# A change to a kernel

A Trainium2 kernel in raw Bass. Each change is traced through the code before it is run; then its result is given, and at the end why.

## The inputs

From the reference program:

~~~python
D_MODEL = 1024
BATCH = 1
SEQ = 512
DEPTH = 2
HGRN_HEADS = 4
HGRN_DK = D_MODEL // (2 * HGRN_HEADS)
HGRN_DV = D_MODEL // (2 * HGRN_HEADS)
RET_HEADS = 4
RET_DK = D_MODEL // (2 * RET_HEADS)
RET_DV = D_MODEL // (2 * RET_HEADS)
LIN_CHUNK = 64
EVEN_COLS = [HGRN_HEADS * HGRN_DK, HGRN_HEADS * HGRN_DK, HGRN_HEADS * HGRN_DV, HGRN_HEADS * HGRN_DV,
             RET_HEADS * RET_DK, RET_HEADS * RET_DK, RET_HEADS * RET_DV, RET_HEADS * RET_DV]
EVEN_MIX_OUT = HGRN_HEADS * HGRN_DV + RET_HEADS * RET_DV
NSA_HD = 64
NSA_HEADS = D_MODEL // NSA_HD
NSA_KV_GROUPS = 2
CMP_BLOCK = 32
CMP_STRIDE = 16
SLC_BLOCK = 64
SLC_TOPN = 16
WINDOW = 512
Q_BLOCK = 128
KVW = NSA_KV_GROUPS * NSA_HD
ODD_COLS = [NSA_HEADS * NSA_HD, KVW, KVW, KVW, KVW, KVW, KVW, 3 * NSA_HEADS]
FFN_HIDDEN = ((8 * D_MODEL // 3 + 255) // 256) * 256
N_EVEN = (DEPTH + 1) // 2
N_ODD = DEPTH // 2
RMS_EPS = 1e-6
NEG_INF = -1e30
FORCE_SCORE = 1e9
GRID_W = 64
CTX_LEN = 256
HEAD_DIM = 64
def setup_inputs(seed=0):
    out = dict(first_inputs(seed))
    for name, value in second_inputs(seed + 1).items():
        if name != "x":
            out[name + "_2"] = value
    return out
def setup_inputs(seed=0):
    import zlib
    import numpy as np
    out = dict(_drawn_inputs(seed))
    spreads = {}
    factors = {'ffn_norm': 2.9,
     'final_norm': 2.957,
     'hgrn_lower_bounds': 8.0,
     'hgrn_out_norm': 5.912,
     'ret_out_norm': 5.916,
     'cmp_pos_k': 64.0,
     'ctx_2': 4.413,
     'ada_b_2': 2.771,
     'diff_lambda_2': 8.0,
     'diff_subln_g_2': 64.0,
     'q_norm_g_2': 39.863,
     'k_norm_g_2': 34.915,
     'conv_b_2': 23.494,
     'cmp_pos_v': 7.491,
     'cmp_w1_k': 4.456,
     'cmp_w2_k': 4.784}
    for name, (base, spread) in spreads.items():
        noise = np.random.default_rng([zlib.crc32(name.encode()), seed]).standard_normal(out[name].shape)
        drawn = base * np.exp(spread * noise) if base else spread * noise
        out[name] = __import__('jax').numpy.asarray(drawn.astype(out[name].dtype))
    for name, factor in factors.items():
        out[name] = (out[name] * factor).astype(out[name].dtype)
    return out
~~~

## The kernel

This version passes the check below. Parts that the changes do not touch are left out, as marked.

~~~python
from contextlib import ExitStack
import numpy as np
import concourse.bass as bass
from concourse import mybir
F32 = mybir.dt.float32
F32R = mybir.dt.float32r
U32 = mybir.dt.uint32
ACT = mybir.ActivationFunctionType
ALU = mybir.AluOpType
AX = mybir.AxisListType
P = 128
T = 512
TT = T // P
D = 1024
KT = D // P
CTX = 256
NK = CTX + T
# ... lines 18 to 23 left out
EPS = 1e-6
# ... lines 25 to 73 left out
for _name, _n in [("ident", P), ("ones", P), ("half_ones", P), ("eps", 1)]:
# ... lines 75 to 82 left out
def counts_before(step):
    at, before = 0, {}
    for name, _ in PLAN:
        before[name] = at
        at += step(name)
# ... lines 88 to 90 left out
G_BEFORE = counts_before(lambda n: 8 if n in ("mix_in", "nsa_in", "attn_in", "conv_in") else 0)
# ... lines 92 to 99 left out
ATT_JOBS = 32
# ... lines 101 to 105 left out
ROPE_AT = {4: (0,), 5: (1,), 6: (2,), 7: (3,), 11: (4,), 12: (5, 6), 13: (7, 8), 14: (9, 10), 15: (11, 12)}
SWAP_HALVES = [*range(16, 32), *range(16)]
V_BANK = (6, 4, 6, 6, 6)
TURNS = [[j] if j < 16 else [16 + 2 * (j - 16), 17 + 2 * (j - 16)] for j in range(ATT_JOBS)]
N_TURNS = 48
def out_tile(t):
    return t // 4 if t < 16 else 4 + (t - 16) // 8
O_READY_AT = {(4 * (u + 1) if u < 4 else 17 + 8 * (u - 3)): (u, (4 * (u + 1) if u < 4 else 16 + 8 * (u - 3)) - 1)
              for u in range(7)}
def row(ap):
    return ap.rearrange("p (a n) -> p a n", a=1)
def program(nc, dram, out):
    with ExitStack() as ctx:
        def sem(name):
# ... lines 120 to 131 left out
        def overlay(prefix, items, start=0):
            at, made = ARENA + start, {}
            for name, shape in items:
                made[name] = nc.alloc_sbuf_tensor_at(prefix + name, shape, F32, offset=at)
                at += size_of(shape)
            assert at <= LIMIT, (prefix, at - LIMIT)
# ... lines 138 to 140 left out
        H_AT = cursor[0]
        h_hi, h_lo = sb("h_hi", [P, KT, T], F32R), sb("h_lo", [P, KT, T], F32R)
        G_HI_AT = cursor[0]
        g_hi = sb("g_hi", [P, KT, T], F32R)
        G_LO_AT = cursor[0]
        g_lo = sb("g_lo", [P, KT, T], F32R)
# ... lines 147 to 156 left out
        ARENA = cursor[0]
        banks = ctx.enter_context(nc.psum_tensor("banks", [P, 8, T], F32))
        psum = [banks[:, b, :] for b in range(8)]
        def table(name, rows=P, cols=P):
            return tab[0:rows, TAB[name]:TAB[name] + cols]
        ident, ones, half_ones = (table(n) for n in ("ident", "ones", "half_ones"))
        eps = table("eps", cols=1)
# ... lines 164 to 168 left out
        N = overlay("norm_", norm_items + centred_items)
        F = overlay("ffn_", [("act", [P, 2, T]), ("hid", [P, 2, T])])
        def place(prefix, at, items):
            made = {}
            for name, shape, dt in items:
                made[name] = nc.alloc_sbuf_tensor_at(prefix + name, shape, dt, offset=at)
                at += size_of(shape)
            return made, at
# ... lines 177 to 193 left out
        S, end = place("nsa_", ARENA, [
            ("qs", [P, NSA_HEADS, T], F32R), ("ks", [P, 2, 2, 2, T], F32R), ("tmp", [P, 2, T], F32),
            ("raw", [P, 2, T], F32), ("r2", [P, 2, 2, T], F32), ("flat", [P, 2, CMP_STRIDE, 2, NC], F32),
            ("v", [P, 2, TT, 2, NSA_D], F32), ("vz", [P, 4, 2, NSA_D], F32), ("kc", [P, 2, 2, NCP], F32R),
            ("gates", [P, TT, 48], F32), ("hid_k", [NSA_D, 2 * NC], F32), ("hid_v", [NSA_D, 2, 4, NCP], F32),
            ("cm", [P, 16], F32), ("cr", [P, 16], F32), ("nm", [P, 2, 2], F32), ("sum", [P, 2, 2], F32),
            ("r", [P, 2, 2], F32), ("pt", [P, 2, 2, T], F32)])
        ROW_SCALE_AT = (LIMIT - 4 * T) // 64 * 64
        assert end <= ROW_SCALE_AT, end - ROW_SCALE_AT
        row_scale = nc.alloc_sbuf_tensor_at("row_scale", [P, T], F32, offset=ROW_SCALE_AT)[:]
        S2, end = place("nsa2_", ARENA + 4 * T * (NSA_HEADS + 8 + 2 + 2),
                        [("pct", [P, 4, TT, P], F32), ("pc", [P, 2, 16, NCP], F32)])
        assert end <= ARENA + 4 * T * (NSA_HEADS + 8 + 2 + 2 + 4) + size_of([P, 2, CMP_STRIDE, 2, NC])
        S3, end = place("nsa3_", H_AT, [("e", [P, 3, 2, T], F32), ("pt", [P, 2, 2, T], F32), ("bias", [P, 4, T], F32)])
        assert end <= G_HI_AT
        S4, end = place("nsa4_", G_HI_AT, [("w1", [P, 2, CMP_STRIDE, NSA_D], F32), ("gw", [P, KT, P], F32),
                                           ("small", [P, 2 * T // 2], F32), ("dist", [P, T], F32)])
        assert end <= G_LO_AT
        S5, end = place("nsa5_", G_LO_AT, [("gw_hi", [P, KT, P], F32R), ("gw_lo", [P, KT, P], F32R),
# ... lines 213 to 223 left out
        c_row = place("rows_", ARENA + 28 * 4 * T, [("c", [P, 2, D], F32)])[0]["c"]
        W4, _ = place("more_", ROW_SCALE_AT - 4 * 4 * D, [(f"w_{part}{s}", [P, KT, P], F32R) for s in (2, 3)
# ... lines 226 to 228 left out
        keep = [("aq", [P, 4, T]), ("bq", [P, 4, T]), ("ak", [P, 4, NK]), ("bk", [P, 2, NK]),
                ("av", [P, KEY_TILES, T]), ("bv", [P, KEY_TILES, P]), ("ao", [P, 4, T]), ("lam", [P, 4]),
                ("nm", [P, 2, 2]), ("sum", [P, 2, 2]), ("r", [P, 2, 2])]
        B2 = overlay("attn_", keep)
        ATT_HIGH = sum(size_of(shape) for _, shape in keep)
        B3 = overlay("attn1_", [("ctx", [P, KT, CTX]), ("avt", [P, 4, NK]), ("bvt", [P, NK]), ("bkt", [P, NK]),
                                ("rope", [P, 2, T]), ("sq", [P, NK]), ("rstd", [P, NK])], ATT_HIGH)
        B4, end = place("attn2_", H_AT, [("e", [P, 3, 2, NK], F32), ("comb", [P, 2, NK], F32), ("pt", [P, 2, NK], F32)])
# ... lines 237 to 244 stand in the diff
        w_hi_done, w_lo_done = sem("w_hi_done"), sem("w_lo_done")
        unit_done = sem("unit_done")
        bank_free = [sem(f"bank_free{s}") for s in range(2)]
        vec_in, tab_in, x_in = sem("vec_in"), sem("tab_in"), [sem(f"x_in{q}") for q in range(4)]
# ... lines 249 to 261 left out
        hid_done, hid_hi, g_ready = sem("hid_done"), sem("hid_hi"), sem("g_ready")
# ... lines 263 to 279 left out
        a_s, a_max, a_exp, a_p, a_t, a_tk, a_o, a_hi = (sem(n) for n in ("a_s", "a_max", "a_exp", "a_p", "a_t",
                                                                        "a_tk", "a_o", "a_hi"))
# ... lines 282 to 285 left out
        f_sq, f_stat, f_ln, f_root, f_o, f_hi = (sem(n) for n in ("f_sq", "f_stat", "f_ln", "f_root", "f_o", "f_hi"))
# ... lines 287 to 309 left out
        def level_parts(e):
            B = 1 << (e - 1)
            return halves(A["cum"], B), halves(A["d"][e % 2], B), halves(A["q"], B), halves(A["k"], B)
        def rope_raw(kind, m):
            return {"aq": B2["aq"][:, m, :], "ak": B2["ak"][:, m, :], "bq": B2["bq"][:, m, :],
                    "bk": B3["bkt"][:]}[kind]
        token_r = aux[:, 56:60]
        def half_cols(half):
            return slice(T // 2 * half, T // 2 * half + T // 2)
        def half_count(r, half):
            return 2 * r - 3 + half
        def halves_before(r, half, step):
            return step * (2 * (r - 4) + half)
        def centred_before(r, half, step):
# ... lines 324 to 335 left out
        def rope_scale(u):
            return B2["ao"][:, u, :] if u < 4 else B2["bk"][:, 0, :]
# ... lines 338 to 341 left out
        def taken(kind, m):
            u = ATT_UNITS.index((kind, m))
            return bank_free[u % 2], PAIR0["attn_in"] + u // 2 + 1
        block = ctx.enter_context(nc.Block())
        @block.sync
        def _(sp):
# ... lines 348 to 360 left out
            for half in range(2):
                for c in range(4):
                    sp.wait_ge(x_new, 4 * KT + KT * half + 2 * c + 2)
                    sp.dma_start(out[2 * c * P:(2 * c + 2) * P, half_cols(half)].rearrange("(k p) t -> p k t", p=P),
                                 x[:, 2 * c:2 * c + 2, half_cols(half)]).then_inc(out_done, 16)
            sp.wait_ge(out_done, 16 * KT)
        @block.gpsimd
        def _(pool):
# ... lines 369 to 407 left out
            def nsa_side():
                p0 = PAIR0["nsa_in"]
                def add_positions(kv):
                    pool.wait_ge(nsa_in, 64)
                    pool.wait_ge(bank_free[kv], p0 + 2)
                    for g in range(2):
                        src = S["r2"][:, kv, g, :].rearrange("p (i c) -> p c i", c=CMP_STRIDE)[:, :, 0:NC]
                        pos = cmp_pos[:, kv, :].rearrange("p (c o) -> p c o", o=1).broadcast_to([P, CMP_STRIDE, NC])
                        pool.tensor_tensor(S["flat"][:, kv, :, g, :], src, pos, ALU.add).then_inc(flat_done, 1)
                def cut_maximum(b):
# ... lines 418 to 420 left out
                    pool.tensor_tensor(pc, pc, cm, ALU.subtract).then_inc(c_sub, 1)
# ... lines 422 to 434 left out
                        pool.tensor_scalar(S3["bias"][:, h % 4, :], dist, -SLOPES[h], None, ALU.mult)\
# ... lines 436 to 451 left out
            def decay(e):
# ... lines 453 to 464 left out
                else:
                    if e == 8:
                        pool.wait_ge(adj_done, 1)
                    cc, dd, fwd, _ = chunk_parts(e)
# ... lines 469 to 494 left out
            for n, (kind, m) in enumerate(ROPE_TILES):
# ... lines 496 to 499 left out
                if kind[0] == "b":
                    pool.wait_ge(rope_n, NORM_TILES.index((kind, m)) + 1)
# ... lines 502 to 514 left out
        def _(act):
# ... lines 516 to 522 left out
            def split_hi(i, s):
# ... lines 524 to 526 left out
                act.activation(w_hi[s][:], w_raw[s][:], ACT.Copy).then_inc(w_hi_done, 1)
            def split_hi_to(slot, i, s, done):
                act.wait_ge(w_loaded[s], 16 * i + 16)
                act.wait_ge(unit_done, done)
                act.activation(w_hi[slot][:], w_raw[s][:], ACT.Copy).then_inc(w_hi_done, 1)
# ... lines 532 to 546 left out
            def pairs(name, body, first=0, count=None):
                p0 = PAIR0[name] + first
                p1 = PAIR0[name] + PAIRS[name] if count is None else p0 + count
                if p0 == 0:
                    for s in range(2):
                        split_next(0, s)
                        body(0, s, s)
                    p0 = 1
                tail = p1 - 1 == LAST_PAIR
                with act.Fori(p0, p1 - tail) as i:
                    for s in range(2):
                        split_next(i, s)
                        if s == 0:
                            load_ada(name, i, first)
                        body(i, s, 2 * (i - PAIR0[name]) + s)
                if tail:
                    for s in range(2):
                        split_next(LAST_PAIR, s)
                        body(LAST_PAIR, s, 2 * (LAST_PAIR - PAIR0[name]) + s)
# ... lines 566 to 569 left out
            def squares(r):
                def body(i, s, m):
# ... lines 572 to 575 left out
                    act.activation(N["sq"][:, bass.ds(m, 1), :], (N["xc"] if r > 4 else x)[:, bass.ds(m, 1), :],
                                   ACT.Square).then_inc(sq_done, 1)
                return body
            def scaled_squares(r, gain):
                def body(i, s, m):
                    act.wait_ge(bank_free[s], i + 1)
                    xm = x[:, bass.ds(m, 1), :]
                    act.activation(h_hi[:, bass.ds(m, 1), :], xm, ACT.Copy,
                                   scale=vec[:, bass.ds(VEC[gain] + m, 1)]).then_inc(y_hi, 1)
                    act.activation(N["sq"][:, bass.ds(m, 1), :], xm, ACT.Square).then_inc(sq_done, 1)
# ... lines 586 to 616 left out
            def root(r):
                act.wait_ge(stat_done, r + 1)
                act.activation(token_r if r < 4 else N["r"][:], psum[2][:, 0:TT], ACT.Sqrt, bias=eps,
                               scale=1.0 / D).then_inc(root_done, 1)
            def head_squares(n):
                o, osq, _ = head(n)
                act.wait_ge(o_sum, n + 1)
                act.activation(o, psum[2 + n % 4], ACT.Copy).then_inc(o_sq, 1)
                act.activation(osq, psum[2 + n % 4], ACT.Square).then_inc(o_sq, 1)
            def head_roots(first):
                for n in range(first, first + 4):
                    act.wait_ge(o_stat, n + 1)
                    act.activation(head(n)[1], psum[2 + n % 4], ACT.Ln, bias=eps, scale=1.0 / P).then_inc(o_ln, 1)
                act.wait_ge(o_ln, first + 4)
                for n in range(first, first + 4):
                    act.activation(head(n)[1], head(n)[1], ACT.Exp, scale=-0.5).then_inc(o_root, 1)
            def head_high(n):
                act.wait_ge(o_done, n + 1)
                act.activation(g_hi[:, n, :], A["o"][:, n % 2, :], ACT.Copy).then_inc(o_hi, 1)
            def first_high(k):
                act.wait_ge(x_in[k // 2], 16)
                act.activation(h_hi[:, k, :], x[:, k, :], ACT.Copy, scale=v("mix0", k)).then_inc(y_hi, 1)
            def first_square(k):
                act.activation(N["sq"][:, k, :], x[:, k, :], ACT.Square).then_inc(sq_done, 1)
# ... lines 641 to 643 left out
            def exponentials_of(e):
                act.wait_ge(lv_d0, e)
                act.wait_ge(lv_d1, e)
                act.activation(A["d"][e % 2][:], A["d"][e % 2][:], ACT.Exp).then_inc(lv_e, 1)
# ... lines 648 to 670 left out
            for u in range(1, MIX_UNITS):
# ... lines 672 to 678 left out
                if u == 4:
                    act.wait_ge(hg_k, 4)
                    act.activation(A["cum"][:], A["cum"][:], ACT.Ln).then_inc(hg_log, 1)
# ... lines 682 to 749 left out
            act.activation(S5["gw_hi"][:], S4["gw"][:], ACT.Copy).then_inc(gw_hi, 1)
            def keys_high(b):
                act.wait_ge(bank_free[b], p0 + 3)
                for g in range(2):
                    for half in range(2):
                        act.activation(S["ks"][64 * half:64 * half + 64, b, 0, g, :],
                                       S["tmp"][64 * g:64 * g + 64, b, :], ACT.Copy).then_inc(k_hi, 1)
            def queries_high(m):
                act.wait_ge(bank_free[m % 2], p0 + 4 + m // 2)
                for half in range(2):
                    rows = slice(64 * half, 64 * half + 64)
                    act.activation(S["qs"][rows, 2 * m + half, :], S["tmp"][rows, m % 2, :], ACT.Copy).then_inc(q_hi, 1)
            def cmp_exponentials(b):
                act.wait_ge(c_sub, b + 1)
                act.activation(S2["pc"][:, b % 2], S2["pc"][:, b % 2], ACT.Exp).then_inc(c_exp, 1)
# ... lines 765 to 768 left out
            for u in range(2, 14):
# ... lines 770 to 786 left out
                if u == 7:
                    act.wait_ge(cmp_out, 1)
                    act.activation(S["kc"][:, 0, :, 0:NC], psum[6][:, 0:2 * NC].rearrange("p (g n) -> p g n", g=2),
                                   ACT.Copy).then_inc(kc_hi, 1)
# ... lines 791 to 796 left out
            for j in range(NSA_JOBS + 2):
# ... lines 798 to 802 left out
                if j > 1:
                    i = j - 2
                    W = P * ((i // 2) % TT + 1)
                    for b in range(2):
# ... lines 807 to 809 left out
                        act.activation(turned_probs(i)[:, b, 0:W], psum[6 + b][:, 0:W], ACT.Copy).then_inc(n_tk, 1)
# ... lines 811 to 819 left out
                if j > 1:
                    i = j - 2
                    if i % 8 == 2 and i > 8:
                        m = i // 8 - 1
                        act.wait_ge(n_o, 8 * (m + 1))
                        act.activation(g_hi[:, m, :], psum[m % 2], ACT.Copy).then_inc(n_hi, 1)
            act.wait_ge(n_o, NSA_JOBS)
            act.activation(g_hi[:, 7, :], psum[1], ACT.Copy).then_inc(n_hi, 1)
# ... lines 828 to 844 left out
            def close_halves(name, r, body):
# ... lines 846 to 857 left out
                def root_half(half):
                    if r > 4:
                        act.wait_ge(var_done, centred_before(r, half, 1) + 1)
                        variances, scale = N["st"][:, 8 * half + 4:8 * half + 6], 1.0
                    else:
                        act.wait_ge(stat_done, half_count(r, half))
                        variances, scale = stat_half(half)[:, 0:2], 1.0 / D
                    act.activation(N["r"][:, 2 * half:2 * half + 2], variances, ACT.Sqrt, bias=eps, scale=scale)\
                       .then_inc(root_done, 1)
                def chunk(half, c):
# ... lines 868 to 870 left out
                    for k in range(2 * c, 2 * c + 2):
                        if more:
                            act.activation(N["sq"][:, k, cols], y[:, k, cols], ACT.Identity,
                                           scale=ln_cols[:, 32 + factor(r, k):33 + factor(r, k)],
                                           bias=modulation(r, k)[1]).then_inc(h_mod, 1)
                        else:
                            act.activation(x[:, k, cols], N["y"][:, k, cols], ACT.Identity, scale=v("ln_g", 24 + k),
                                           bias=v("ln_b", 24 + k)).then_inc(x_new, 1)
                    if more:
                        act.wait_ge(h_mod, halves_before(r, half, KT) + 2 * c + 2)
                        act.activation(h_hi[:, two, cols], N["sq"][:, two, cols], ACT.Copy).then_inc(y_hi, 1)
# ... lines 882 to 911 left out
            def settle(r, k):
                j = 8 * (r - 5) + k
                act.activation(x[:, bass.ds(k, 1), :], N["y"][:, bass.ds(k, 1), :], ACT.Identity,
                               scale=ln_cols[:, bass.ds(j, 1)], bias=aux[:, bass.ds(j, 1)]).then_inc(x_new, 1)
# ... lines 916 to 925 left out
            def settle_first(i, s, m):
                act.activation(x[:, bass.ds(m, 1), :], N["xc"][:, bass.ds(m, 1), :], ACT.Copy,
                               scale=ln_cols[:, bass.ds(24 + m, 1)]).then_inc(x_new, 1)
# ... lines 929 to 932 left out
            for k in range(KT):
                act.wait_ge(ctx_h, k + 1)
                act.activation(g_hi[:, k, 0:CTX], B3["ctx"][:, k, :], ACT.Copy).then_inc(c_hi, 1)
# ... lines 936 to 942 left out
            def logarithms(us):
                act.wait_ge(x_new, KT)
                for u in us:
                    act.wait_ge(rope_st, u + 1)
                    act.activation(rope_scale(u), rope_sums(u), ACT.Ln, bias=eps, scale=1.0 / 64).then_inc(rope_ln, 1)
            def inverse_roots(us):
                act.wait_ge(rope_ln, us[-1] + 1)
                for u in us:
                    act.activation(rope_scale(u), rope_scale(u), ACT.Exp, scale=-0.5).then_inc(rope_root, 1)
            def copy_keys(n):
                g, half = n // 2, n % 2
                act.wait_ge(rope_done, len(ROPE_TILES))
                act.activation(B2["bk"][64 * half:64 * half + 64, g, :], B3["bkt"][64 * g:64 * g + 64, :], ACT.Copy)\
                   .then_inc(bk_copied, 1)
            for u in range(2, 18):
# ... lines 958 to 964 left out
                if u == 6:
                    act.wait_ge(lam_sum, 1)
                    act.activation(B2["lam"][:, 0:2], psum[7][:, 0:2], ACT.Exp).then_inc(lam_exp, 1)
# ... lines 968 to 975 left out
            def exponentials(j, b):
                act.wait_ge(a_max, 2 * j + b + 1)
                src = banks[:, 2 + 2 * b:4 + 2 * b, :].rearrange("p a t -> p (a t)")[:, 0:NK]
                act.activation(B4["e"][:, j % 3, b, :], src, ACT.Exp, bias=B2["nm"][:, j % 2, b:b + 1],
                               accum_out=B2["sum"][:, j % 2, b:b + 1]).then_inc(a_exp, 1)
            def copy_lot(t):
# ... lines 982 to 985 left out
                    act.wait_ge(a_o, t - 3)
                act.activation(probs(t), turned, ACT.Copy).then_inc(a_tk, 1)
                if O_READY_AT.get(t) is not None:
                    u, last = O_READY_AT[t]
# ... lines 990 to 995 stand in the diff
                    copy_keys(j - 4)
                if len(lots) > 1:
                    copy_lot(lots[0])
                    lots = lots[1:]
                if j < ATT_JOBS:
                    if j > 1:
                        act.wait_ge(a_p, TURNS[j - 2][-1] + 1)
                    if j > 2:
# ... lines 1004 to 1024 stand in the diff
                for g in range(4):
                    name = f"mlp{layer}_up{g}"
                    def hidden(i, s, m, base=HIDDEN_BEFORE[name]):
                        act.wait_ge(unit_done, 2 * i + s + 1)
                        act.activation(F["act"][:, s, :], psum[s], ACT.Relu).then_inc(bank_free[s], 1)
                        act.wait_ge(hid_done, base + m + 1)
                        act.activation(g_hi[:, bass.ds(m, 1), :], row(F["hid"][:, s, :]), ACT.Copy).then_inc(hid_hi, 1)
                    if g == 0:
# ... lines 1033 to 1041 left out
                        pairs(name, body, 2 - layer)
                    else:
                        pairs(name, hidden)
                    if g < 3:
                        pairs(f"mlp{layer}_down{g}", nothing)
# ... lines 1047 to 1049 left out
            def take_c(i, s, m):
                if s == 0:
                    act.wait_ge(unit_done, 2 * i + 1)
                    act.activation(C["c"][:], psum[0], ACT.Copy).then_inc(bank_free[0], 1)
                else:
                    act.wait_ge(bank_free[1], i + 1)
            def gated(i, s, m):
                k = m - 16
                act.wait_ge(hid_done, HIDDEN_BEFORE["conv_in"] + k + 1)
                act.activation(g_hi[:, bass.ds(k, 1), :], row(C["hid"][:, s, :]), ACT.Copy).then_inc(hid_hi, 1)
# ... lines 1060 to 1066 left out
        def _(dve):
# ... lines 1068 to 1098 left out
            def pairs(name, body, first=0, count=None):
                p0 = PAIR0[name] + first
                p1 = PAIR0[name] + PAIRS[name] if count is None else p0 + count
                if p0 == 0:
                    for s in range(2):
                        split_next(0, s)
                        body(0, s, s)
                    p0 = 1
                tail = p1 - 1 == LAST_PAIR
                with dve.Fori(p0, p1 - tail) as i:
                    for s in range(2):
                        split_next(i, s)
                        if s:
                            take_ada(name, i, first)
                        body(i, s, 2 * (i - PAIR0[name]) + s)
                if tail:
                    for s in range(2):
                        split_next(LAST_PAIR, s)
                        body(LAST_PAIR, s, 2 * (LAST_PAIR - PAIR0[name]) + s)
            def nothing(i, s, m):
                pass
            def close_sums(r):
# ... lines 1121 to 1123 left out
                dve.tensor_tensor(N["s2"][:], N["s2"][:], N["sq"][:, last, :], ALU.add).then_inc(s2_done, 1)
# ... lines 1125 to 1161 left out
            def head_norm(n):
                raw, rstd, gate = head(n)
# ... lines 1164 to 1168 left out
                if n > 1:
                    dve.wait_ge(g_ready, n - 1)
# ... lines 1171 to 1173 left out
            def head_low(n):
                dve.wait_ge(o_hi, n + 1)
                dve.tensor_tensor(g_lo[:, n, :], A["o"][:, n % 2, :], g_hi[:, n, :].bitcast(F32), ALU.subtract)\
                   .then_inc(g_ready, 1)
            def first_low(k):
                dve.wait_ge(y_hi, k + 1)
                dve.scalar_tensor_tensor(h_lo[:, k, :], x[:, k, :], v("mix0", k), h_hi[:, k, :].bitcast(F32), ALU.mult,
                                         ALU.subtract).then_inc(h_ready, 1)
# ... lines 1182 to 1186 left out
            dve.tensor_tensor(A["ex"][:, :, 0], lb0, mx, ALU.subtract).then_inc(lb_m, 1)
            dve.tensor_tensor(A["ex"][:, :, 1], lb1, mx, ALU.subtract).then_inc(lb_m, 1)
# ... lines 1189 to 1224 left out
            def forget(h):
                dve.wait_ge(hg_sig, h + 1)
                dve.tensor_scalar(A["cum"][:, h, :], A["k"][:, h, :], A["lb"][:, h, 3:4], A["lb"][:, h, 2:3], ALU.mult,
                                  ALU.add).then_inc(hg_f, 1)
                dve.wait_ge(hg_f, h + 1)
                dve.tensor_scalar(A["k"][:, h, :], A["cum"][:, h, :], -1.0, 1.0, ALU.mult, ALU.add).then_inc(hg_k, 1)
            def cumulate():
# ... lines 1232 to 1234 left out
                dve.tensor_tensor_scan(cum, reset, cum, 0.0, ALU.mult, ALU.add).then_inc(hg_cum, 1)
# ... lines 1236 to 1254 left out
            def exponents(e):
# ... lines 1256 to 1262 left out
                else:
                    cc, dd, _, bwd = chunk_parts(e)
# ... lines 1265 to 1290 left out
            def retention_scores(n):
                at = 0
# ... lines 1293 to 1451 left out
            for u in range(2, 14):
# ... lines 1453 to 1471 left out
                if u == 7:
                    dve.wait_ge(kc_hi, 1)
                    dve.tensor_tensor(S["kc"][:, 1, :, 0:NC], psum[6][:, 0:2 * NC].rearrange("p (g n) -> p g n", g=2),
                                      S["kc"][:, 0, :, 0:NC].bitcast(F32), ALU.subtract).then_inc(kc_lo, 1)
# ... lines 1476 to 1487 left out
            def low_out(m, ready, bank):
                dve.wait_ge(ready, m + 1)
                dve.tensor_tensor(g_lo[:, m, :], bank, g_hi[:, m, :].bitcast(F32), ALU.subtract).then_inc(g_ready, 1)
# ... lines 1491 to 1553 left out
            def gated_residual(name, part, r=None):
                def body(i, s, m):
                    dve.wait_ge(unit_done, 2 * i + s + 1)
                    xm = x[:, bass.ds(m, 1), :]
                    dve.scalar_tensor_tensor(xm, row(psum[s]), mod[:, bass.ds(8 * part + m, 1), 0], xm,
                                             ALU.mult, ALU.add).then_inc(bank_free[s], 1)
                    if r:
                        dve.wait_ge(bank_free[s], i + 1)
                        dve.wait_ge(shift_done, r - 4)
                        dve.scalar_tensor_tensor(N["xc"][:, bass.ds(m, 1), :], row(psum[3]), -1.0 / P, xm,
                                                 ALU.mult, ALU.add).then_inc(xc_done, 1)
# ... lines 1565 to 1570 left out
            def close_halves(name, part, r, body):
# ... lines 1572 to 1621 left out
                def scale(half):
# ... lines 1623 to 1695 left out
            for k in range(KT):
                dve.tensor_scalar(B3["ctx"][:, k, :], B3["ctx"][:, k, :], modcol(1, k, 1), modcol(0, k, 1),
                                  ALU.mult, ALU.add).then_inc(ctx_h, 1)
# ... lines 1699 to 1703 left out
            dve.memset(B2["lam"][:, 2:4], 0.0).then_inc(lam_prod, 1)
            dve.wait_ge(lam_prod, 1)
            dve.tensor_tensor(B2["lam"][0:64, 2:4], lam[:, :, 0], lam[:, :, 1], ALU.mult).then_inc(lam_prod, 1)
            def take_unit(u):
# ... lines 1708 to 1710 left out
                if kind == "aq":
                    dve.tensor_scalar(B2["aq"][:, m, :], psum[s], 0.125, None, ALU.mult).then_inc(bank_free[s], 1)
                elif kind == "bq":
                    dve.tensor_copy(B2["bq"][:, m, :], psum[s]).then_inc(bank_free[s], 1)
# ... lines 1715 to 1718 left out
            lc = B2["lam"]
# ... lines 1720 to 1731 left out
            def turn_halves(n):
# ... lines 1733 to 1736 left out
                if kind[0] == "b":
                    norm_rows(NORM_TILES.index((kind, m)))
# ... lines 1739 to 1747 left out
                dve.tensor_tensor(raw[:, w - T:w], sine, rope_cos[:, n % 2, :], ALU.add).then_inc(rope_done, 1)
            def copy_values(n):
                dve.wait_ge(vt_done, 2 + n + 1)
                dst = B2["bv"][:] if n == 0 else B2["av"][:, :, (n - 1) * P:n * P]
                dve.tensor_copy(dst, two_banks(V_BANK[n]).rearrange("p (k n) -> p k n", n=P)).then_inc(vt_copied, 1)
            p0 = PAIR0["attn_in"]
# ... lines 1754 to 1765 left out
                    turn_halves(n)
                take_unit(u)
            copy_values(3)
            def low_out2(u):
                dve.wait_ge(a_hi, u + 1)
                dve.tensor_tensor(g_lo[:, u, :], psum[u % 2], g_hi[:, u, :].bitcast(F32), ALU.subtract)\
                   .then_inc(g_ready, 1)
            for j in range(ATT_JOBS + 1):
                if j < ATT_JOBS:
                    if j > 1:
                        dve.wait_ge(a_exp, 2 * j - 2)
                    for b in range(2):
                        dve.wait_ge(a_s, 2 * j + b + 1)
                        sums = banks[:, 2 + 2 * b:4 + 2 * b, :].rearrange("p a t -> p (a t)")[:, 0:NK]
                        dve.tensor_reduce(B2["nm"][:, j % 2, b:b + 1], sums, AX.X, ALU.max, negate=True)\
# ... lines 1781 to 1783 left out
                if j:
                    i = j - 1
                    dve.wait_ge(a_exp, 2 * i + 2)
                    e, r = B4["e"][:, i % 3], B2["r"][:, i % 2, :]
                    landed(dve.reciprocal(r, B2["sum"][:, i % 2, :]))
                    if i < 16:
                        landed(dve.tensor_scalar(r[:, 1:2], r[:, 1:2], lc[:, 3:4], None, ALU.mult))
                        landed(dve.tensor_scalar(e[:, 1, :], e[:, 1, :], r[:, 1:2], None, ALU.mult))
                        if i > 1:
                            dve.wait_ge(a_t, i - 1)
                        dve.scalar_tensor_tensor(B4["comb"][:, i % 2, :], e[:, 0, :], r[:, 0:1], e[:, 1, :],
                                                 ALU.mult, ALU.add).then_inc(a_p, 1)
                    else:
                        for b in range(2):
# ... lines 1798 to 1815 stand in the diff
                    def hidden(i, s, m, base=HIDDEN_BEFORE[name]):
                        dve.wait_ge(bank_free[s], i + 1)
                        dve.tensor_tensor(F["hid"][:, s, :], F["act"][:, s, :], F["act"][:, s, :], ALU.mult)\
                           .then_inc(hid_done, 1)
                        dve.wait_ge(hid_hi, base + m + 1)
                        dve.tensor_tensor(g_lo[:, bass.ds(m, 1), :], row(F["hid"][:, s, :]),
                                          g_hi[:, bass.ds(m, 1), :].bitcast(F32), ALU.subtract).then_inc(hid_lo, 1)
                    if g == 0:
                        open_halves(name, hidden)
                    if layer == 0 and g == 0:
# ... lines 1826 to 1830 left out
                        pairs(name, hidden, 2)
                    else:
                        pairs(name, hidden, 1 if g == 0 else 0)
# ... lines 1834 to 1839 left out
            gated_residual("out2", 2, 5)
# ... lines 1841 to 1861 left out
            def gated(i, s, m):
# ... lines 1863 to 1867 left out
                dve.tensor_tensor(g_lo[:, bass.ds(k, 1), :], row(C["hid"][:, s, :]),
                                  g_hi[:, bass.ds(k, 1), :].bitcast(F32), ALU.subtract).then_inc(g_ready, 1)
                dve.wait_ge(g_ready, G_BEFORE["conv_in"] + k + 1)
# ... lines 1871 to 1879 left out
        def _(pe):
            def unit(i, s, moving, kts=KT, fresh=None, inside=None):
# ... lines 1882 to 1884 left out
                for bank, hi, lo in moving:
                    for n, k in enumerate(fresh[2][:kts] if fresh else range(kts)):
                        if fresh:
                            pe.wait_ge(fresh[0], fresh[1] + n + 1)
# ... lines 1889 to 1895 left out
            def token_shift(p0):
                pe.wait_ge(bank_free[0], p0 + 1)
                pe.matmul(psum[3], ones, x[:, 0, :], start=True, stop=True).then_inc(shift_done, 1)
            def pairs(name, hi, lo, kts=KT, first=0, count=None, fresh=None, r=None):
                p0 = PAIR0[name] + first
                p1 = PAIR0[name] + PAIRS[name] if count is None else p0 + count
                if fresh:
                    unit(p0, 0, [(psum[0], hi, lo)], kts, fresh)
                    unit(p0, 1, [(psum[1], hi, lo)], kts, inside=(2, lambda: token_shift(PAIR0[name])) if r and r > 4 else None)
                    p0 += 1
                with pe.Fori(p0, p1 - 1 if r else p1) as i:
                    unit(i, 0, [(psum[0], hi, lo)], kts)
                    unit(i, 1, [(psum[1], hi, lo)], kts)
                if r:
                    close_halves(name, r, hi, lo, kts)
# ... lines 1911 to 2052 left out
            def stat(n):
                pe.wait_ge(o_sq, 2 * n + 2)
                pe.matmul(psum[2 + n % 4], ones, head(n)[1], start=True, stop=True).then_inc(o_stat, 1)
# ... lines 2056 to 2067 left out
            def ret_out(n):
                pe.wait_ge(o_ln, n + 1)
                at = 0
# ... lines 2071 to 2102 left out
            for part in (range(0, 4), range(4, KT)):
                for s in range(2):
# ... lines 2105 to 2107 left out
                    for k in part:
                        pe.wait_ge(g_ready, k + 1)
# ... lines 2110 to 2216 left out
            for j in range(NSA_JOBS + 4):
# ... lines 2218 to 2249 left out
                if j >= 4:
# ... lines 2251 to 2255 left out
                    if b == 0 and i % 8 == 0 and m >= 2:
                        pe.wait_ge(g_ready, G_BEFORE["nsa_in"] + m - 1)
# ... lines 2258 to 2303 left out
            for u in range(2, 18):
# ... lines 2305 to 2307 left out
                if u == 5:
                    pe.wait_ge(lam_prod, 2)
                    pe.matmul(psum[7][:, 0:2], ones, B2["lam"][:, 2:4], start=True, stop=True).then_inc(lam_sum, 1)
# ... lines 2311 to 2318 left out
            def turn_lot(j, t):
                b = 0 if j < 16 else t % 2
                src = B4["comb"][:, j % 2, :] if j < 16 else B4["e"][:, j % 3, b, :]
# ... lines 2322 to 2327 left out
            def add_lot(t):
                u = out_tile(t)
                pe.wait_ge(a_tk, t + 1)
                if t in (8, 12):
                    pe.wait_ge(a_hi, u - 1)
                qi, h = t % 4, t // 4
                o = psum[u % 2][:, qi * P:(qi + 1) * P]
                values = B2["av"][:, :, h * P:(h + 1) * P]
# ... lines 2336 to 2338 left out
                mm.then_inc(a_o, 1)
            def add_two_lots(t):
                u = out_tile(t)
                pe.wait_ge(a_tk, t + 2)
                if t in (16, 24):
                    pe.wait_ge(a_hi, u - 1)
                if t in (32, 40):
                    pe.wait_ge(g_ready, G_BEFORE["attn_in"] + u - 5)
                m, qi = (t - 16) // 8, (t - 16) // 2 % 4
                values = B2["bv"][:, :, 64 * (m // 2):64 * (m // 2) + 64]
                for k in range(KEY_TILES):
                    for half in range(2):
                        o = psum[u % 2][64 * half:64 * half + 64, qi * P:(qi + 1) * P]
                        mm = pe.matmul(o, values[:, k, :], probs(t + half)[:, k * P:(k + 1) * P], start=(k == 0),
# ... lines 2353 to 2358 stand in the diff
                if j == 2:
                    pe.wait_ge(vt_copied, 7)
                if j == 16:
                    pe.wait_ge(bk_copied, 4)
                if j < ATT_JOBS:
                    qi = j % 4
                    m = j // 4 if j < 16 else (j - 16) // 4
                    for b in range(2):
                        if j:
                            pe.wait_ge(a_exp, 2 * j + b - 1)
                        rows = slice(64 * b, 64 * b + 64)
                        q = B2["aq" if j < 16 else "bq"][rows, m, qi * P:(qi + 1) * P]
                        keys = B2["ak"][rows, m, :] if j < 16 else B2["bk"][rows, m // 2, :]
                        for a, (c0, c1) in enumerate(((0, T), (T, NK))):
                            mm = pe.matmul(banks[:, 2 + 2 * b + a, 0:c1 - c0], q, keys[:, c0:c1], start=True, stop=True)
# ... lines 2374 to 2390 stand in the diff
                    if g == 0:
                        open_halves(f"mlp{layer}_up{g}", 5 + 2 * layer)
                    pairs(f"mlp{layer}_up{g}", h_hi, h_lo, first=1 if g == 0 else 0)
                    pairs(f"mlp{layer}_down{g}", g_hi, g_lo, fresh=(hid_lo, 8 * (4 * layer + g), IN_ORDER),
                          r=6 + 2 * layer if g == 3 else None)
            mlp(0)
            open_halves("conv_in", 6)
            pairs("conv_in", h_hi, h_lo, first=1)
            pairs("out3", g_hi, g_lo, fresh=(g_ready, G_BEFORE["conv_in"], IN_ORDER), r=7)
            mlp(1)
def tiles(a, n_in=None):
# ... lines 2402 to 2413 left out
def lay_out(w):
    w = {k: np.asarray(a) for k, a in w.items()}
    u = {}
    hgrn = tiles(w["even_w_in"][0])
    u["mix_in"] = hgrn[[4, 5, 6, 7, 0, 1, 2, 3, *range(8, 16), 24, 25, 26, 27, 16, 20, 17, 21, 18, 22, 19, 23,
                        28, 29, 30, 31]]
    u["out0"] = tiles(w["even_w_out"][0])
    for layer in range(2):
        gate_up, down = tiles(w["ffn_w_gate_up"][layer]), w["ffn_w_down"][layer]
        h0, half = 0, gate_up.shape[0] // 2
        for g, n in enumerate(FFN_GROUPS):
            u[f"ffn{layer}_up{g}"] = np.stack([gate_up[h0:h0 + n], gate_up[half + h0:half + h0 + n]], 1)\
                .reshape(2 * n, P, KT * P)
            u[f"ffn{layer}_down{g}"] = tiles(down[h0 * P:(h0 + n) * P])
# ... lines 2428 to 2430 left out
    attn, u["out2"] = tiles(w["attn_w_in_2"][0]), tiles(w["attn_w_out_2"][0])
# ... lines 2432 to 2465 left out
def shape_tables():
# ... lines 2467 to 2482 left out
    bias = -slopes[None, :, None, :, None] * far_c[:, None, :, None, :]
# ... lines 2484 to 2505 left out
~~~

## The check

Each version is built for the chip and then run in the instruction-level simulator with its race detector on. The run must end, and the outputs must be finite and agree with the reference within bounds. A version can fail by a data race, a semaphore race, a deadlock, NaN or inf, wrong values, a read of memory that it has not written, or a refusal by the build. The simulator fills memory that was never written with NaN and refuses most reads of bytes that still belong to an earlier tile.

## Change 1, to the kernel above

~~~diff
--- before.py
+++ after.py
@@ -237,8 +237,8 @@
         assert end <= G_HI_AT
         def probs(t):
             return B4["comb" if t >= 16 and t % 4 > 1 else "pt"][:, t % 2, :]
-        spare = B4["e"][:].rearrange("p n b t -> p (n b t)")[:, 0:8 * T].rearrange("p (n t) -> p n t", t=T)
-        B4["osq"], B4["rstd"], B4["o"] = spare[:, 0:4, :], spare[:, 4:8, :], B4["comb"][:, :, 0:T]
+        for name, at, tiles_of in (("rstd", 0, 4), ("osq", 16 * T, 4), ("o", 32 * T, 2)):
+            B4[name] = place(f"attn3_{name}", ARENA + ATT_HIGH + at, [(name, [P, tiles_of, T], F32)])[0][name]
         C = overlay("conv_", [("u", [P, T + 2]), ("c", [P, T]), ("y", [P, KT, T]), ("hid", [P, 2, T])])
         cosines, sines = B3["rope"][:, 0, :], B3["rope"][:, 1, :]
         w_loaded = [sem(f"w_loaded{s}") for s in range(2)]
@@ -990,6 +990,9 @@
                     act.wait_ge(a_o, last + 1)
                     dst = B2["ao"][:, u, :] if u < 4 else g_hi[:, u, :]
                     act.activation(dst, psum[u % 2], ACT.Copy).then_inc(a_hi, 1)
+            def head_logarithm(h):
+                act.wait_ge(f_stat, h + 1)
+                act.activation(B4["rstd"][:, h, :], psum[2 + h], ACT.Ln, bias=eps, scale=1.0 / P).then_inc(f_ln, 1)
             for j in range(ATT_JOBS + 2):
                 lots = TURNS[j - 2] if j > 1 else []
                 if 4 <= j < 8:
@@ -1004,21 +1007,30 @@
                         act.wait_ge(a_t, TURNS[j - 3][-1] + 1)
                     exponentials(j, 0)
                     exponentials(j, 1)
+                if j == ATT_JOBS + 1:
+                    head_logarithm(2)
+                    head_logarithm(3)
                 for t in lots:
                     copy_lot(t)
+                if j == ATT_JOBS:
+                    head_logarithm(0)
+                    head_logarithm(1)
+            def head_root(h):
+                act.wait_ge(f_ln, h + 1)
+                act.activation(B4["rstd"][:, h, :], B4["rstd"][:, h, :], ACT.Exp, scale=-0.5).then_inc(f_root, 1)
+            def head_high(h):
+                act.wait_ge(f_o, h + 1)
+                act.activation(g_hi[:, h, :], B4["o"][:, h % 2, :], ACT.Copy).then_inc(f_hi, 1)
+            head_root(0)
+            head_root(1)
             act.wait_ge(a_o, N_TURNS)
             act.activation(g_hi[:, 7, :], psum[1], ACT.Copy).then_inc(a_hi, 1)
-            for h in range(4):
-                act.activation(B4["osq"][:, h, :], B2["ao"][:, h, :], ACT.Square).then_inc(f_sq, 1)
-            for h in range(4):
-                act.wait_ge(f_stat, h + 1)
-                act.activation(B4["rstd"][:, h, :], psum[2 + h], ACT.Ln, bias=eps, scale=1.0 / P).then_inc(f_ln, 1)
-            act.wait_ge(f_ln, 4)
-            for h in range(4):
-                act.activation(B4["rstd"][:, h, :], B4["rstd"][:, h, :], ACT.Exp, scale=-0.5).then_inc(f_root, 1)
-            for h in range(4):
-                act.wait_ge(f_o, h + 1)
-                act.activation(g_hi[:, h, :], B4["o"][:, h % 2, :], ACT.Copy).then_inc(f_hi, 1)
+            head_high(0)
+            head_root(2)
+            head_high(1)
+            head_root(3)
+            head_high(2)
+            head_high(3)
             load_row()
             last_product("out2", 5)
             def mlp(layer):
@@ -1798,18 +1810,30 @@
                             dve.tensor_scalar(e[:, b, :], e[:, b, :], r[:, b:b + 1], None, ALU.mult).then_inc(a_p, 1)
                         if i in (22, 26, 30):
                             low_out2(4 + (i - 22) // 4)
+                        if i in (20, 21, 24, 25):
+                            h = (20, 21, 24, 25).index(i)
+                            dve.wait_ge(a_hi, h + 1)
+                            ao = B2["ao"][:, h, :]
+                            dve.tensor_tensor(B4["osq"][:, h, :], ao, ao, ALU.mult).then_inc(f_sq, 1)
+            def scaled_head(h):
+                dve.wait_ge(f_root, h + 1)
+                if h > 1:
+                    dve.wait_ge(g_ready, G_BEFORE["attn_in"] + 4 + h - 1)
+                dve.scalar_tensor_tensor(B4["o"][:, h % 2, :], B2["ao"][:, h, :], lc[:, 2:3], B4["rstd"][:, h, :],
+                                         ALU.mult, ALU.mult).then_inc(f_o, 1)
+            def low_head(h):
+                dve.wait_ge(f_hi, h + 1)
+                dve.tensor_tensor(g_lo[:, h, :], B4["o"][:, h % 2, :], g_hi[:, h, :].bitcast(F32), ALU.subtract)\
+                   .then_inc(g_ready, 1)
+            scaled_head(0)
+            scaled_head(1)
             low_out2(7)
-            for h in range(5):
-                if h < 4:
-                    if h > 1:
-                        dve.wait_ge(g_ready, G_BEFORE["attn_in"] + 4 + h - 1)
-                    dve.wait_ge(f_root, h + 1)
-                    dve.scalar_tensor_tensor(B4["o"][:, h % 2, :], B2["ao"][:, h, :], lc[:, 2:3], B4["rstd"][:, h, :],
-                                             ALU.mult, ALU.mult).then_inc(f_o, 1)
-                if h:
-                    dve.wait_ge(f_hi, h)
-                    dve.tensor_tensor(g_lo[:, h - 1, :], B4["o"][:, (h - 1) % 2, :], g_hi[:, h - 1, :].bitcast(F32),
-                                      ALU.subtract).then_inc(g_ready, 1)
+            low_head(0)
+            scaled_head(2)
+            low_head(1)
+            scaled_head(3)
+            low_head(2)
+            low_head(3)
             def mlp(layer):
                 for g in range(4):
                     name = f"mlp{layer}_up{g}"
@@ -2353,6 +2377,11 @@
                                        stop=(k == KEY_TILES - 1))
                         if k == KEY_TILES - 1:
                             mm.then_inc(a_o, 1)
+            def head_sums(h):
+                if h in (0, 2):
+                    pe.wait_ge(a_exp, 2 * ATT_JOBS - 1 + h // 2)
+                pe.wait_ge(f_sq, h + 1)
+                pe.matmul(psum[2 + h], ones, B4["osq"][:, h, :], start=True, stop=True).then_inc(f_stat, 1)
             for j in range(ATT_JOBS + 2):
                 if j == 1:
                     turn_values_of_unit(4)
@@ -2374,17 +2403,21 @@
                         mm.then_inc(a_s, 1)
                 if j > 1:
                     first = TURNS[j - 2][0]
+                    if j == ATT_JOBS + 1:
+                        head_sums(2)
                     turn_lot(j - 2, first)
                     if 0 < first < 17:
                         add_lot(first - 1)
                     elif first:
                         add_two_lots(first - 2)
+                    if j == ATT_JOBS:
+                        head_sums(0)
+                        head_sums(1)
+                    if j == ATT_JOBS + 1:
+                        head_sums(3)
                     if first > 15:
                         turn_lot(j - 2, first + 1)
             add_two_lots(N_TURNS - 2)
-            for h in range(4):
-                pe.wait_ge(f_sq, h + 1)
-                pe.matmul(psum[2 + h], ones, B4["osq"][:, h, :], start=True, stop=True).then_inc(f_stat, 1)
             pairs("out2", g_hi, g_lo, fresh=(g_ready, G_BEFORE["attn_in"], (4, 5, 6, 7, 0, 1, 2, 3)), r=5)
             def mlp(layer):
                 for g in range(4):
~~~

### Trace

1. The diff, in order:
   - Setup: `B4["rstd"]`, `["osq"]`, `["o"]` move from views of `e`/`comb` to tensors at `ARENA + ATT_HIGH` plus 0, `16 * T`, `32 * T`.
   - ACT: new `head_logarithm` (psum 2+h, f_stat, f_ln), called at j=32 and j=33. After the loop, `head_root` and `head_high` interleave with the psum[1] copy. The ACT squares are gone.
   - DVE: squares into `osq` at i in (20, 21, 24, 25) on a_hi and f_sq. The tail becomes `scaled_head`/`low_head` around `low_out2(7)`.
   - PE: `head_sums` into psum 2 to 5, gated by a_exp and f_sq, called at j=32 and j=33. The tail matmuls are gone.

2. Placement. `rstd` is 4·512·4 = 8192 B, and `16 * T` = 8192. `osq` covers 8192 to 16384. `o` is 2·512·4 = 4096 B, covering 16384 to 20480. B3 from the same base has ctx 8·256·4 = 8192 and avt 4·768·4 = 12288, which ends at 20480. The new tensors therefore cover exactly ctx and avt, and touch none of bvt, bkt, rope, sq or rstd. B3 runs on to 36864 B under the overlay assert, so space suffices.

3. Are ctx and avt dead before the new writes? The printed ctx uses end with `c_hi` before the unit loop. The values in avt are turned by PE, and `copy_values` waits `vt_done`; PE itself waits `vt_copied, 7` at j=2. The first new write is DVE at i=20, behind `a_hi` and behind a_exp of job 20, whose scores PE issued after that wait. It is ordered. `rstd` is first written by ACT at j=32, later still.

4. Does anything later overlay the new tensors too early? The `keep` list adds up to 8192+8192+12288+6144+12288+3072+8192 = 58368 plus four small tensors, so with KEY_TILES 6 ATT_HIGH is about 58.6 thousand bytes. `c_row` lies at 28·4·512 = 57344 to 65536, so it overlaps the new `rstd`, as well as the end of `ao` and `lam`. If `load_row()` fills it (its body is left out), it is issued on ACT after `head_high(3)`, which waits `f_o` ≥ 4. That count means all four `scaled_head` instructions, the last readers of `rstd`, `ao` and `lc`, are complete. Of the arena, `low_head(3)` reads only `o`, above 65536. Closed.
   `W4` may reach down to `o`, since LIMIT is not shown. Its printed ACT writer `split_hi_to` waits `unit_done`; its arguments are left out, but a unit of out2 needs g_ready of all eight tiles through `fresh`, hence every `low_head`. The printed lines show no conflict.

5. Does `head_sums` overwrite scores still being read? Scores of branch 0 are in banks 2, 3 and those of branch 1 in 4, 5. `exponentials(31, 0)` brings a_exp to 63 and `exponentials(31, 1)` to 64. `head_sums(0)` waits 2·32-1+0 = 63, then heads 0 and 1 write banks 2 and 3. `head_sums(2)` waits 64, then heads 2 and 3 write banks 4 and 5. The DVE maxima of those banks precede, because exponentials wait `a_max`. PE has no further scores at j≥32. The outputs use banks 0 and 1; where `turn_lot` lands is left out, but the copies go through `turned`, and 0 to 5 are occupied by outputs and scores through the loop. No collision is shown.

6. The DVE squares. O_READY_AT gives u=0..3 at t=4, 8, 12, 16. The last, t=16, is copied by ACT at j=18. DVE i=20 is trip j=21 and waits a_hi ≥ 1; i=21 waits 2, i=24 waits 3, i=25 waits 4. All are met by ACT work of j≤18, whose needs are DVE scalings of jobs ≤16 and maxima of jobs ≤18. `ao` is not rewritten after these copies. The product has three SBUF F32 operands on full partitions, legal on DVE; the fp32 matmul with `ones` then waits `f_sq`. Increments come in order 1, 2, 3, 4.

7. Can the PE and ACT tail lock? TURNS[30] = [44, 45] and TURNS[31] = [46, 47].
   PE j=32: turn 44, add 42/43, sums 0, sums 1, turn 45. ACT j=32: copy 44, copy 45, log 0, log 1. Copy 45 needs turn 45, behind sums 0 and 1, which need only a_exp 63 and f_sq 2, both earlier. Passes.
   PE j=33: sums 2, turn 46, add 44/45, sums 3, turn 47. ACT j=33: copy 46, log 2, log 3, copy 47. Copy 46 needs turn 46. Add 44/45 needs a_tk 46, supplied by j=32. Log 3 needs f_stat 4 from sums 3, which stands before turn 47; turn 47 can need at most copy 46, already before the logs. Copy 47 follows turn 47, and the printed `a_o` wait `t - 3` is 44, met by add 42/43. Then `add_two_lots(46)` finds a_tk 48. No cycle.

8. The ACT and DVE tail. ACT: root 0, root 1, a_o 48, copy of tile 7 (a_hi 8), high 0, root 2, high 1, root 3, high 2, high 3. DVE: scaled 0, scaled 1, low_out2(7), low 0, scaled 2, low 1, scaled 3, low 2, low 3. Scaled 0 and 1 need f_root 1 and 2. `low_out2(7)` needs a_hi 8, where ACT waits only for PE. High 0 has f_o 1 already. Low 0 gets f_hi 1; scaled 2 gets f_root 3, before high 1. Low 1 gets f_hi 2, scaled 3 gets f_root 4, then high 2 and high 3 get f_o 3 and 4. It runs through.

9. Slot reuse in `o`. Scaled 2 rewrites slot 0 after waiting g_ready ≥ G+4+1: four `low_out2` plus low 0. Low 0 itself waited f_hi 1, so ACT has read slot 0 as well. Scaled 3 waits G+6, that is low 1, with f_hi 2. Both readers are covered. The removed `f_ln` ≥ 4 is replaced by h+1 per head, and the logarithms are issued 0, 1, 2, 3 on ACT, strict FIFO by the Trainium skill's ScalarE queue rule. Since the Exp waits on the Ln's own completion, no read-after-write is left to the queue.

10. Do removed waits leave out2 exposed? PE used to wait f_sq, which came after tile 7's copy, before out2. Now unit(p0, 0) can start in psum[0] on g_ready G+1. The last tile in psum[0] is u=6, read by ACT at t=41 and by DVE `low_out2(6)` at i=30. Turn 47 consumed the probabilities of job 31, whose DVE scaling comes after `low_out2(6)` and after its a_hi 7 wait; DVE is strict FIFO and job 31's `landed` reciprocal stands between. So psum[0] is free. psum[1] is first written by unit(p0, 1), after the fresh unit has waited for all eight g_ready counts, including `low_out2(7)`. `token_shift` writes psum[3] later again, after log 1 fed root 1 and g_ready.

11. The fresh order (4,5,6,7,0,1,2,3) matches g_ready: tiles 4, 5, 6 in the loop, 7, then 0 to 3. Redefined ACT names `head_high` and new `head_root` are bound after the earlier section's printed definitions, and `head_roots` is a different name. `h` is already a local in the DVE body. The arithmetic is unchanged: square, mean over P, Ln, Exp at -0.5, times `ao` and `lc[:, 2:3]`.

12. Weighing. No fault was found. The riskiest new access is PE writing psum[2] to psum[5] inside the attention loop, closed by `pe.wait_ge(a_exp, 2 * ATT_JOBS - 1 + h // 2)`. Next is the early start of out2 in psum[0], closed through job 31's probabilities. What remains is in omitted lines: the turned banks and other users of the old ctx/avt bytes. The forecast is a pass.

Verdict before the run: it passes the check (chance of passing: 87 in 100).

### Result

The version passed the check.

## Why change 1 passed

A near version failed with a data race:

~~~text
PsumBankConflict: PSUM bank conflict (core 0): Activation READ(banks) and the earlier PE WRITE(banks) both use PSUM bank 7, partitions 0-31, and nothing orders them: the earlier instruction is PE instruction #7215 and engine Activation is only synchronized with PE instructions through #7214.
Prior Instruction I-16013 :  PE Matmult wait:S[f_root]>=0 out=[dt.float32@banks_set+3840:[[4096, 128], [1, 256]]] in=[dt.float32@attn8192_f_151_set:[[2048, 128], [1, 256]], dt.float32@tab_62_set+128:[[385, 128], [1, 128]]] start_tensor_calc=True stop_tensor_calc=True tile_size=(128, 128) tile_position=(0, 0)  update:S[f_stat]++1
[cut]
~~~

From that version to this one (the hunks that bear on the fault; 5 others are left out):

~~~diff
--- before.py
+++ after.py
@@ -320,5 +315,4 @@
                     "bk": B3["bkt"][:]}[kind]
         token_r = aux[:, 56:60]
-        head_sums = psum[7][:, T // 2:T]
         def half_cols(half):
             return slice(T // 2 * half, T // 2 * half + T // 2)
@@ -997,4 +991,7 @@
                     dst = B2["ao"][:, u, :] if u < 4 else g_hi[:, u, :]
                     act.activation(dst, psum[u % 2], ACT.Copy).then_inc(a_hi, 1)
+            def head_logarithm(h):
+                act.wait_ge(f_stat, h + 1)
+                act.activation(B4["rstd"][:, h, :], psum[2 + h], ACT.Ln, bias=eps, scale=1.0 / P).then_inc(f_ln, 1)
             for j in range(ATT_JOBS + 2):
                 lots = TURNS[j - 2] if j > 1 else []
@@ -1011,12 +1008,28 @@
                     exponentials(j, 0)
                     exponentials(j, 1)
+                if j == ATT_JOBS + 1:
+                    head_logarithm(2)
+                    head_logarithm(3)
                 for t in lots:
                     copy_lot(t)
-                if j + 1 in LOW_HEAD_AT:
-                    h = LOW_HEAD_AT[j + 1]
-                    act.wait_ge(f_o, h + 1)
-                    act.activation(g_hi[:, h, :], B4["o"][:, h % 2, :], ACT.Copy).then_inc(f_hi, 1)
+                if j == ATT_JOBS:
+                    head_logarithm(0)
+                    head_logarithm(1)
+            def head_root(h):
+                act.wait_ge(f_ln, h + 1)
+                act.activation(B4["rstd"][:, h, :], B4["rstd"][:, h, :], ACT.Exp, scale=-0.5).then_inc(f_root, 1)
+            def head_high(h):
+                act.wait_ge(f_o, h + 1)
+                act.activation(g_hi[:, h, :], B4["o"][:, h % 2, :], ACT.Copy).then_inc(f_hi, 1)
+            head_root(0)
+            head_root(1)
             act.wait_ge(a_o, N_TURNS)
             act.activation(g_hi[:, 7, :], psum[1], ACT.Copy).then_inc(a_hi, 1)
+            head_high(0)
+            head_root(2)
+            head_high(1)
+            head_root(3)
+            head_high(2)
+            head_high(3)
             load_row()
             last_product("out2", 5)
@@ -2367,4 +2378,9 @@
                         if k == KEY_TILES - 1:
                             mm.then_inc(a_o, 1)
+            def head_sums(h):
+                if h in (0, 2):
+                    pe.wait_ge(a_exp, 2 * ATT_JOBS - 1 + h // 2)
+                pe.wait_ge(f_sq, h + 1)
+                pe.matmul(psum[2 + h], ones, B4["osq"][:, h, :], start=True, stop=True).then_inc(f_stat, 1)
             for j in range(ATT_JOBS + 2):
                 if j == 1:
@@ -2388,4 +2404,6 @@
                 if j > 1:
                     first = TURNS[j - 2][0]
+                    if j == ATT_JOBS + 1:
+                        head_sums(2)
                     turn_lot(j - 2, first)
                     if 0 < first < 17:
@@ -2393,13 +2411,13 @@
                     elif first:
                         add_two_lots(first - 2)
+                    if j == ATT_JOBS:
+                        head_sums(0)
+                        head_sums(1)
+                    if j == ATT_JOBS + 1:
+                        head_sums(3)
                     if first > 15:
                         turn_lot(j - 2, first + 1)
-                if j - 19 in range(12) and (j - 19) % 3 < 2:
-                    h, n = divmod(j - 19, 3)
-                    pe.wait_ge(f_sq, h + 1)
-                    pe.wait_ge(f_root, 2 * h + n)
-                    pe.matmul(head_sums, ones, B4["osq"][:, h, half_cols(n)], start=True, stop=True).then_inc(f_stat, 1)
             add_two_lots(N_TURNS - 2)
-            pairs("out2", g_hi, g_lo, fresh=(g_ready, G_BEFORE["attn_in"], OUT2_ORDER), r=5)
+            pairs("out2", g_hi, g_lo, fresh=(g_ready, G_BEFORE["attn_in"], (4, 5, 6, 7, 0, 1, 2, 3)), r=5)
             def mlp(layer):
                 for g in range(4):
~~~

The likeliest place to break was the bank that receives the head sums while attention jobs still run. Here `pe.matmul(psum[2 + h], ones, ...)` uses banks 2 to 5, and only after the last scores. `pe.wait_ge(a_exp, 2 * ATT_JOBS - 1 + h // 2)` waits 63 before banks 2 and 3 and 64 before banks 4 and 5. ACT reads each bank only after `act.wait_ge(f_stat, h + 1)`.

The near version put the sums in `head_sums = psum[7][:, T // 2:T]`. The message shows this write: `banks_set+3840` is 7·512+256, 256 columns wide, with `S[f_root]>=0`, so it is head 0, half 0, issued at j=19. The unordered access is an ACT read that meets this earlier write. The matmul's own waits, on `f_sq` and `f_root`, cannot hold back a later read; ACT would have to wait for the matmul, but it was synchronized only through PE #7214, and the matmul is #7215. The reader is likely `copy_lot` taking a turned lot; the message does not name it, and the source line is left out.

The rule comes from the message, and the Trainium skill's PSUM page agrees: two engines on one bank and quadrant must be ordered, even at different columns. Change 1 keeps the sums out of bank 7.

On a chip. No chip run of this version is shown, and a pass in the simulator leaves that open.

The trace in hindsight. The forecast was right. Step 5 decided it: banks 2 to 5, with `a_exp` at 63 and 64, recounts correctly, and ACT's two exponentials of job 31 supply those values. Step 7 shows that the added PE and ACT trips do not lock. Step 5 left open where `turn_lot` lands; the message places an ACT read in bank 7, and the pass settles that the sums do not meet the turned lots in the simulator. Steps 3 and 4 rested on left-out lines for the last readers of ctx and avt, `load_row` and `W4`; step 7's "can need at most copy 46" did too. The pass settles these for the simulator only.

To carry over. When a small matmul is moved into a running pipeline, list every engine that touches its whole PSUM bank at that trip, and find the wait that orders each one, even where the columns are disjoint.
